# A change to a kernel

A Trainium2 kernel in raw Bass. Each change is traced through the code before it is run; then its result is given, and at the end why.

## The inputs

From the reference program:

~~~python
D_MODEL = 1024
BATCH = 1
SEQ = 256
DEPTH = 2
HEAD_DIM = 64
ROPE_THETA = 10000.0
EPS = 1e-6
Q_BLOCK = 128
A_HEADS = 4
MOBA_BLOCK = 256
MOBA_TOPK = 3
B_HEADS = 8
B_KV_HEADS = 2
WINDOW = 128
C_HEADS = 4
C_HALF = HEAD_DIM // 2
N_BRANCH = 3
D_FF = 2816
CONV_W = 3
A_W = A_HEADS * HEAD_DIM
B_QW = B_HEADS * HEAD_DIM
B_KVW = B_KV_HEADS * HEAD_DIM
C_W = C_HEADS * HEAD_DIM
IN_SIZES = (A_W, A_W, A_W, B_QW, B_KVW, B_KVW, C_W, C_W, C_W, N_BRANCH * D_MODEL)
IN_COLS = sum(IN_SIZES)
SPLIT_POINTS = tuple(np.cumsum(IN_SIZES)[:-1].tolist())
DEPTH_2 = 4
N_MIXERS = 3
RET_HEADS = 4
RET_DK = D_MODEL // RET_HEADS
RET_DV = 2 * RET_DK
RET_CHUNK = 128
GN_EPS = 1e-5
LRU_WIDTH = (5 * D_MODEL) // 4
LRU_BLOCKS = 10
LRU_BLOCK_DIM = LRU_WIDTH // LRU_BLOCKS
CONV_WIDTH = 4
LRU_C = 8.0
MLA_HEADS = 8
MLA_NOPE = 128
MLA_ROPE = 64
MLA_V = 128
MLA_Q_RANK = 384
MLA_KV_RANK = 256
ATTN_BLOCK = 128
D_FF_2 = 4 * D_MODEL
ROPE_BASE = 10000.0
LN_EPS = 1e-5
RMS_EPS = 1e-6
def setup_inputs(seed=0):
    out = dict(first_inputs(seed))
    for name, value in second_inputs(seed + 1).items():
        if name != "x":
            out[name + "_2"] = value
    return out
def setup_inputs(seed=0):
    import zlib
    import numpy as np
    out = dict(_drawn_inputs(seed))
    spreads = {}
    factors = {'qn_a': 8.0,
     'kn_a': 8.0,
     'qn_b': 8.0,
     'kn_b': 8.0,
     'sinks': 7.847,
     'qn_c': 4.759,
     'kn_c': 4.295,
     'subln': 4.365,
     'mlp_norm': 3.463,
     'conv_b': 5.791,
     'ret_gn_g_2': 8.0,
     'lru_conv_b_2': 8.0,
     'lru_b_a_2': 8.0,
     'lru_b_x_2': 8.0,
     'mla_q_norm_2': 8.0,
     'mla_kv_norm_2': 8.0,
     'mla_w_uq_2': 3.663}
    for name, (base, spread) in spreads.items():
        noise = np.random.default_rng([zlib.crc32(name.encode()), seed]).standard_normal(out[name].shape)
        drawn = base * np.exp(spread * noise) if base else spread * noise
        out[name] = __import__('jax').numpy.asarray(drawn.astype(out[name].dtype))
    for name, factor in factors.items():
        out[name] = (out[name] * factor).astype(out[name].dtype)
    return out
~~~

## The kernel

This version passes the check below. Parts that the changes do not touch are left out, as marked.

~~~python
from contextlib import ExitStack
import numpy as np
import concourse.bass as bass
from concourse import mybir
ALU = mybir.AluOpType
ACT = mybir.ActivationFunctionType
F32 = mybir.dt.float32
F32R = mybir.dt.float32r
I32 = mybir.dt.int32
AX = mybir.AxisListType.X
P = 128
S = 256
TT = S // P
D = 1024
DT = D // P
DEPTH = 2
ROWS_DMAS = 5 * DEPTH
HD = 64
EPS = 1e-6
LN_EPS = 1e-5
ALPHA = (2.0 * 4) ** 0.25
A_H, B_H, B_KV, C_H = 4, 8, 2, 4
# ... lines 23 to 39 left out
NBANK, NSUM = 8, 4
# ... lines 41 to 45 left out
C_SS64 = C_CC64 + TT * HD
C_CC32 = C_SS64 + TT * HD
# ... lines 48 to 60 left out
def shape_constants():
# ... lines 62 to 69 left out
    for dim, cc, ss in ((HD, C_CC64, C_SS64), (32, C_CC32, C_SS32)):
# ... lines 71 to 99 left out
class Ring:
# ... lines 101 to 104 left out
    def use(self, width, key=None, at=0):
        if key is not None:
            self.left[key] = [u for r, u in self.latest.items() if r >= width]
        self.width, self.at = width, at
# ... lines 109 to 119 left out
def plan():
    slots, banks, tabs, his = Ring(NSLOT), Ring(NBANK), Ring(1), Ring(1)
    banks.use(NSUM)
# ... lines 123 to 134 left out
    def head(name, weights, ns, out, keys, dmas=1):
        rows(name, 0)
        slot(weights, ns, dmas=dmas)
# ... lines 138 to 140 left out
    for L in range(DEPTH):
        head(f"n1{L}", f"w_in{L}", PAIRS[0], f"qkv{L}", [(6, tt) for tt in range(TT)])
        banks.use(NBANK)
# ... lines 144 to 151 left out
        bank(f"qk{L}", range(7))
        if L == 0:
            bank("par", [0])
        gate([3])
        bank(f"s{L}", range(4))
        gate([4, 5])
        bank(f"s{L}", range(4, 8))
        bank(f"pt{L}", range(4))
        bank(f"y{L}", [0])
        gate([6, 7])
        bank(f"s{L}", range(8, 12))
        bank(f"pt{L}", range(4, 8))
        bank(f"y{L}", [1])
        gate([8, 9])
        bank(f"s{L}", range(12, 16))
        bank(f"pt{L}", range(8, 12))
        bank(f"y{L}", [2])
        bank(f"s{L}", range(16, 20))
        gate([10])
        bank(f"pt{L}", [12, 13])
        bank(f"yt{L}", range(3), True)
        bank(f"y{L}", [3])
        gate([11])
        bank(f"pt{L}", [14, 15])
        bank(f"y{L}", [4])
        banks.use(NSUM, f"att{L}")
        slot(f"w_p{L}", [0])
        bank(f"m{L}", range(4))
        slot(f"w_p{L}", [1, 2])
        bank(f"m{L}", [4, 5])
        bank(f"yt{L}", [3], True)
        slot(f"w_p{L}", [3])
        bank(f"m{L}", [6, 8, 7, 9, 10, 11])
        for f in range(4):
            his.take(f"merged{L}", f)
        slot(f"w_out{L}", range(4))
        head(f"n2{L}", f"up{L}", [(0, i) for i in range(2)], f"uph{L}", range(TT), 2)
        bank(f"up{L}", [(0, 0)])
        his.take(f"hidb{L}", 0)
        for n in range(1, 11):
            slot(f"up{L}", [(n, 0), (n, 1)])
            bank(f"up{L}", [(n, 0)])
            if n == 1:
                bank(f"up{L}", [(0, 1)])
            bank(f"up{L}", [(n, 1)])
            if n < 9:
                slot(f"down{L}", [n])
            his.take(f"hidb{L}", n)
        slot(f"down{L}", range(9, 12))
    def mlp(n):
        head(f"ln{2 * n}", f"w1_{n}", range(2), f"w1h_{n}", range(TT))
        bank(f"w1_{n}", [0])
        his.take(f"hid{n}", 0)
        for s in range(2, 16):
            slot(f"w1_{n}", [s])
            bank(f"w1_{n}", [(s, j) for j in range(2)])
            if s == 2:
                bank(f"w1_{n}", [1])
            if s < 15:
                slot(f"w2_{n}", [s - 1])
        for s in range(1, 16):
            his.take(f"hid{n}", s)
        slot(f"w2_{n}", range(14, 17))
# ... lines 215 to 221 stand in the diff
            slot(k + "w", [c])
            bank(k + "w", [c])
        for c in (10, 12, 14):
            slot(k + "w", [c, c + 1])
            bank(k + "w", [(c, tt) for tt in range(TT)])
        tabs.take(k + "decay", 0, weight=16)
        bank(k + "s", range(4))
# ... lines 229 to 236 stand in the diff
        bank(k + "t", range(2, 8), True)
        slot(k + "wo", range(8))
    def layer_norm(n):
        tabs.take("ln", n, weight=32)
    retention(0)
    layer_norm(0)
    mlp(0)
    layer_norm(1)
    head("ln1", "lw", range(2), "lwh", range(TT))
    banks.use(NBANK)
    slot("lw", [2])
    bank("lw", [2, 0, 1])
    for c in (3, 4):
        slot("lw", [c])
        bank("lw", [c])
    tabs.take("lg", 0, weight=32)
    slot("lw", [5])
    bank("lw", [5])
    bank("lg", range(6))
    slot("lw", [6])
    bank("lw", [6])
    bank("lg", range(6, 10))
    banks.use(NSUM, "lru", 1)
    for c in range(7, 10):
        slot("lw", [c])
        bank("lw", [c])
    for g in range(3):
        his.take("lru", g)
    slot("lwo", range(5))
    layer_norm(2)
    mlp(1)
    layer_norm(3)
    rows("ln3", 0)
    slot("mw", [0, 1])
    bank("mw", [0])
    rows("ln3", 1)
    bank("mw", [1])
    banks.use(NBANK)
    slot("mw", [2], dmas=2)
    bank("mw", [2])
    bank("mc", [0, 1])
    bank("mk", [0])
    for f in range(5):
        his.take("mc", f)
    for i in range(4):
        slot("muq", [i], 3 * 2 * (NOPE + ROPE), dmas=4)
        bank("mq", ([0, 4], [1], [2, 5], [3])[i])
        if i == 0:
            bank("mc", [2])
    slot("mukv", range(2))
    bank("mkv", range(4))
    bank("ms", range(8))
    bank("mkv", [4, 6])
    bank("mp", range(4))
    bank("mkv", [5, 7])
    bank("my", range(2))
    bank("mp", range(4, 8))
    banks.use(NSUM, "mla")
    bank("mt", range(2), True)
    bank("my", range(2, 4))
    bank("mt", range(2, 4), True)
    slot("mwo", range(4))
    layer_norm(4)
# ... lines 300 to 306 left out
def build(nc, I, out):
    slots, banks, tabs, his = plan()
    with ExitStack() as ctx:
# ... lines 310 to 329 left out
        arena = sb("arena", 17408)
        zeros = sb("zeros", 512, dt=mybir.dt.bfloat16)
        bank = [ctx.enter_context(nc.psum_tensor(f"bank{r}", [P, 512], F32)) for r in range(NSUM)]
# ... lines 333 to 349 left out
        mt1 = area(0, 4, 512)
# ... lines 351 to 358 left out
        y1 = xn
# ... lines 360 to 363 left out
        cgv = area(0, 4, 2, S)
        sgl = area(2048, 4, S)
        hq = area(4096, 3, 2, S)
# ... lines 367 to 395 left out
        yT1 = parts(1, 0, 1, 2048, DT, S)
# ... lines 397 to 410 left out
        bank_full = [sem(f"bank_full{r}") for r in range(NBANK)]
        bank_read = [sem(f"bank_read{r}") for r in range(NBANK)]
        names = ("ident_loaded loaded gain_loaded pos_loaded x_loaded0 x_loaded1 rows_loaded grows_loaded tok_loaded zeroed angles_ready softplus_in softplus_exp lam_in lam_exp "
                 "x_squared var_ready std_ready xn_ready qk_squared qk_var qk_std c_scaled roped_ab roped_c "
                 "scores_max probs diff_ready yc_var yc_std yc_ready branches_added merge_added merged acc_full x_ready x_halves "
                 "conv_scaled silu_done hid_ready hid_used relu_done rot_out gn_var gn_std ro_gated "
                 "ry_ready lru_nl lru_gelu lru_exp lru_ratio lru_root lru_product lru_y mcT_ready ckv_squared ckv_var ckv_std cn_ready "
                 "mla_max mla_probs tab_full tab_free hi_out product_ready ln_mean ln_std ln_scaled trig_ready out_ready stored").split()
        V = {n: sem(n) for n in names}
# ... lines 420 to 422 left out
        class Splitter:
# ... lines 424 to 431 left out
            def through(self, u):
                self.upto(u.seq)
# ... lines 434 to 436 left out
        def _(sp):
# ... lines 438 to 463 left out
            for L in range(DEPTH):
# ... lines 465 to 496 left out
                put(slots[f"w_p{L}", 0], rows(of("w_pa"), 0))
                put(slots[f"w_p{L}", 1], rows(of("w_pb"), 0))
                put(slots[f"w_p{L}", 2], rows(of("w_pb"), 256))
                put(slots[f"w_p{L}", 3], rows(of("w_pc"), 0))
                for c in range(4):
                    put(slots[f"w_out{L}", c], rows(of("w_out"), c * 256))
# ... lines 503 to 607 left out
        def _(pe):
# ... lines 609 to 773 left out
            def down(name, s, hid0):
                pe.wait_ge(V["hid_ready"], hid0 + s)
                accumulate(slots[name, s], hidden(s), False, V["hid_used"])
# ... lines 777 to 787 left out
            pe.sem_inc(V["hid_used"], 1)
# ... lines 789 to 815 left out
            for L in range(DEPTH):
# ... lines 817 to 844 left out
                def probs(g, js, first, between=None):
# ... lines 846 to 857 left out
                    for j in range(nh):
                        in_sbuf(f"pt{L}", [js[j]])
                        for tt in range(TT):
                            if g == 0:
                                c = V1A + j * HD
                            elif g < 3:
                                c = V1B + (j % 2) * HD
                            else:
                                c = V1C + ((g - 3) * 2 + j) * HD
                            weighted(o[:, (tt * nh + j) * HD:(tt * nh + j + 1) * HD], pt1[:, g % 2, j, :],
                                     lambda k, c=c: v1[:, k, c:c + HD], tt,
# ... lines 869 to 895 left out
                def y_turned():
                    in_sbuf(f"y{L}", range(3))
                    for i in range(3):
                        transposes(banks[f"yt{L}", i], y1, 2 * i)
# ... lines 900 to 902 left out
                def merged(b, f):
                    ks = ((0, 1), (2, 3, 4, 5), (6, 7))[b]
                    o, end = open_bank(banks[f"m{L}", 4 * b + f])
                    for j in range(2):
                        for k in ks:
                            w, c = tall(slots[f"w_p{L}", k // 2].r), (2 * f + j) * P
                            product(o[:, j * S:(j + 1) * S], lambda i: w[i][:, k % 2, c:c + P],
                                    lambda i: yT1[i][:, k, :], k == ks[0], k == ks[-1],
                                    end if (j, k) == (1, ks[-1]) else None)
                in_sbuf(f"yt{L}", [0])
                arrived(slots[f"w_p{L}", 0])
                for f in range(4):
                    merged(0, f)
                freed(slots[f"w_p{L}", 0])
                in_sbuf(f"yt{L}", [1, 2])
                for c in (1, 2):
                    arrived(slots[f"w_p{L}", c])
# ... lines 920 to 922 left out
                transposes(banks[f"yt{L}", 3], y1, 6)
                merged(1, 2)
                in_sbuf(f"yt{L}", [3])
                arrived(slots[f"w_p{L}", 3])
                merged(2, 0)
                merged(1, 3)
                for c in (1, 2):
                    freed(slots[f"w_p{L}", c])
                for f in range(1, 4):
                    merged(2, f)
                freed(slots[f"w_p{L}", 3])
                sum_banks_left(f"att{L}")
                turned = rms_turned(f"n2{L}", 2 * L + 1)
                project(f"w_out{L}", 4, mrgs, lambda c: pe.wait_ge(V["merged"], L * 4 + (c + 1)), turned)
# ... lines 937 to 1144 left out
        def col(a, n=1):
            return stat[:, a:a + n]
# ... lines 1147 to 1153 left out
        Y_SSQ, Y_VAR, Y_STD, Y_R = 280, 288, 296, 304
# ... lines 1155 to 1161 left out
        def sm(g, k, tt=None, j=None):
# ... lines 1163 to 1198 left out
        def _(act):
# ... lines 1200 to 1208 left out
            for r in range(NBANK):
# ... lines 1210 to 1255 left out
            for L in range(DEPTH):
# ... lines 1257 to 1286 left out
                                last = A(o[:, tt, at:at + n], bank[u.r][:, c0:c0 + n], ACT.Copy)
                            last.then_inc(bank_read[u.r], 1)
                def gate(n):
                    u = banks[f"g{L}", n]
                    full(act, u)
                    copy(gat[:, 2 * n:2 * n + 2, :], bank[u.r][:, :].rearrange("p (a s) -> p a s", s=S), u,
                         func=ACT.Tanh, scale=0.5)
                def turned(js, g):
                    for i, j in enumerate(js):
                        u = banks[f"pt{L}", j]
                        full(act, u)
                        copy(pt1[:, g % 2, i, :], bank[u.r][:, 0:MAP], u)
                def gate_split(n):
                    weights.through(slots[f"w_in{L}", 9 + n])
                gate_split(3)
                gate(0)
                gate_split(4)
                gate(1)
                gate_split(5)
                gate(2)
                for i in range(0, 7, 2):
                    u = banks[f"qk{L}", i]
                    n = 2 if i < 6 else 1
                    full(act, u)
                    copy(qkT[:, 2 * i:2 * i + n, :], bank[u.r][:, 0:n * S].rearrange("p (a s) -> p a s", s=S), u)
                gate_split(6)
                gate(3)
                def softmax(g):
                    exps("scores_max", "probs", g, L * 5 + (g + 1), (HD if g < 3 else 32) ** -0.5, sc1,
                         g in (1, 2))
                gate_split(7)
                softmax(0)
                act.wait_ge(V["lam_in"], L + 1)
                A(col(LAM_E, 2), col(LAM, 2), ACT.Exp).then_inc(V["lam_exp"], 1)
                gate(4)
                gate_split(8)
                gate(5)
                turned((0, 1, 2, 3), 0)
                gate_split(9)
                softmax(1)
                gate(6)
                gate_split(10)
                gate(7)
                turned((4, 5, 6, 7), 1)
                gate_split(11)
                softmax(2)
                gate(8)
                weights.through(slots[f"w_p{L}", 0])
                gate(9)
                turned((8, 9, 10, 11), 2)
                softmax(3)
                weights.through(slots[f"w_p{L}", 1])
                gate(10)
                turned((12, 13), 3)
                softmax(4)
                for i in range(3):
                    hi_part(f"yt{L}", i, yT1)
                gate(11)
                turned((14, 15), 4)
                weights.through(slots[f"w_p{L}", 2])
                act.wait_ge(V["yc_var"], L + 1)
                A(col(Y_STD, 8), col(Y_VAR, 8), ACT.Sqrt).then_inc(V["yc_std"], 1)
                weights.through(slots[f"w_p{L}", 3])
                weights.through(slots[f"w_out{L}", 0])
# ... lines 1351 to 1356 stand in the diff
                for c in range(3):
                    weights.ahead(slots[f"w_out{L}", c])
                rms_norm(f"n2{L}", 2 * L + 1)
                weights.ahead(slots[f"w_out{L}", 3])
                back_copies(f"uph{L}", range(2))
                def step(s, n):
                    for gv in range(2):
                        weights.ahead(slots[f"up{L}", (s, gv)])
                        u = banks[f"up{L}", (s, gv)]
                        full(act, u)
                        for j in range(2):
                            f = gv * FFT + 2 * s + j
                            i = A(cgv[:, 2 * (s % 2) + j, gv, :], bank[u.r][:, j * S:(j + 1) * S], ACT.Identity,
                                  scale=par[:, L, PF_CW + 4 * FFT + f:PF_CW + 4 * FFT + f + 1], bias=par[:, L, PF_CB + f:PF_CB + f + 1])
                        i.then_inc(V["conv_scaled"], 1)
                        if gv:
                            evacuated(act, banks[f"up{L}", (s, 0)])
                            A(sgl[:, 2 * (s % 2):2 * (s % 2) + 2, :], cgv[:, 2 * (s % 2):2 * (s % 2) + 2, 0, :],
                              ACT.Silu).then_inc(V["silu_done"], 1)
                    if 0 < s < 9:
                        weights.ahead(slots[f"down{L}", s])
                    act.wait_ge(V["product_ready"], n + 1)
                    A(hid[0][:, s % 3, :, :], hq[:, s % 3, :, :], ACT.Copy).then_inc(V["hi_out"], 1)
                for s in range(11):
                    step(s, L * 11 + s)
                for s in (9, 10):
                    weights.ahead(slots[f"down{L}", s])
            def copies(name, k, dst, func=ACT.Copy):
                u = banks[name, k]
                full(act, u)
                copy(dst, bank[u.r][:, :].rearrange("p (a s) -> p a s", s=dst.shape[-1]), u, func=func)
            def layer_norm(n, last=False):
                roots_next()
                for tt in range(TT):
                    act.wait_ge(V["ln_mean"], 2 * n + tt + 1)
                    A(lnsq, xn[:, tt, :], ACT.Square, bias=col(LNEG + tt), accum_out=col(LSSQ + tt))
                    act.drain()
                    A(col(LSTD + tt), col(LSSQ + tt), ACT.Sqrt, scale=1.0 / D, bias=col(LEPS)).then_inc(V["ln_std"], 1)
                    if not last:
                        hi_rows(f"ln{n}", tt)
            def mlp(n):
                w1, w2 = f"w1_{n}", f"w2_{n}"
                def step(s, n):
                    weights.ahead(slots[w1, s])
                    if s < 2:
                        u = banks[w1, s]
                        full(act, u)
                        copy(hq[:, s % 3, :, :], bank[u.r][:, :].rearrange("p (a s) -> p a s", s=S), u, func=ACT.Relu)
                    if s > 1:
                        weights.ahead(slots[w2, s - 1])
                    if s > 2:
                        act.wait_ge(V["hid_used"], 1 + 16 + 13 * (n // 16) + s - 2)
                    act.wait_ge(V["product_ready"], 22 + n + 1)
                    A(hid[0][:, s % 3, :, :], hq[:, s % 3, :, :], ACT.Copy).then_inc(V["hi_out"], 1)
                back_copies(f"w1h_{n}", range(2))
                for s in range(16):
                    step(s, 16 * n + s)
                weights.ahead(slots[w2, 15])
            def project(name, n):
                for c in range(n - 1):
                    weights.ahead(slots[name, c])
            def retention(n):
                k = f"r{n}"
                def values(c):
# ... lines 1421 to 1601 left out
        def _(dve):
            T, TS, TTO = nc.vector.tensor_copy, nc.vector.tensor_scalar, nc.vector.tensor_tensor
            STT, RED = nc.vector.scalar_tensor_tensor, nc.vector.tensor_reduce
            def d():
                dve.drain()
# ... lines 1607 to 1611 left out
            def lo_part(name, k, o):
                u = banks[name, k]
                dve.wait_ge(V["hi_out"], his[name, k].uses + 1)
                k = k if isinstance(k, int) else k[1]
                TTO(o[1][:, 2 * k:2 * k + 2, :], bank[u.r][:, :].rearrange("p (a s) -> p a s", s=S),
                    f32(o[0][:, 2 * k:2 * k + 2, :]), ALU.subtract).then_inc(bank_read[u.r], 1)
# ... lines 1618 to 1635 left out
            def rstd(ssq, var, std, r, n, denom, eps, ready, rooted, count):
                TS(col(var, n), col(ssq, n), 1.0 / denom, eps, ALU.mult, ALU.add).then_inc(V[ready], 1)
# ... lines 1638 to 1640 left out
            def rms_norm(name, n):
                half = n % 2 * D
                for tt in range(TT):
# ... lines 1644 to 1647 left out
                    TS(col(N_VAR + tt), col(N_SSQ + tt), 1.0 / D, EPS, ALU.mult, ALU.add).then_inc(V["var_ready"], 1)
# ... lines 1649 to 1665 left out
            def masked_max(name, ms, sc, g, mask, scale, maxed, sink=None):
# ... lines 1667 to 1671 left out
                RED(sm(g, 0, 0), sc[:, g % 2, :, 0:P], AX, ALU.max)
                RED(sm(g, 0, 1), sc[:, g % 2, :, P:MAP], AX, ALU.max)
                d()
                if sink is None:
                    TS(sm(g, 1), sm(g, 0), -scale, None, ALU.mult).then_inc(V[maxed], 1)
                else:
                    TS(sm(g, 0), sm(g, 0), scale, None, ALU.mult)
# ... lines 1679 to 1682 left out
                    TS(sm(g, 1), sm(g, 0), -1.0, None, ALU.mult)
# ... lines 1684 to 1686 left out
            def lo_hidden(h, r):
                dve.wait_ge(V["hi_out"], h.uses + 1)
                TTO(hid[1][:, r, :, :], hq[:, r, :, :], f32(hid[0][:, r, :, :]), ALU.subtract)\
                    .then_inc(V["hid_ready"], 1)
            def angles(s):
# ... lines 1692 to 1697 left out
                if s == 1:
                    d()
                    TS(ang[:, 0:2, :], posf.rearrange("p (o s) -> p o s", o=1).to_broadcast([P, 2, S]),
                       con[:, C_INV:C_INV + 1], None, ALU.mult)
                    for i in (2, 3):
                        TS(ang[:, i, :], posf, con[:, C_INV + i - 1:C_INV + i], None, ALU.mult)
                if s == 2:
                    d()
                    TS(even, ang[:, 0:4:2, :], float(1 / (2 * np.pi)), 0.25, ALU.mult, ALU.add)
                    TS(odd, ang[:, 1:4:2, :], float(1 / (2 * np.pi)), 0.0, ALU.mult, ALU.add)
                if s in (3, 4):
                    d()
                    TS(rows, rows, turn if s == 3 else -turn, None, ALU.add)
# ... lines 1711 to 1714 left out
                if s == 8:
                    d()
                    TS(ang[:, 0:4:2, :], ang[:, 0:4:2, :], float(np.pi / 2), None, ALU.add)
                if s == 9:
                    d()
                    TS(rows, ang, 3.1415925, -3.1415925, ALU.min, ALU.max).then_inc(V["angles_ready"], 1)
            d()
            for L in range(DEPTH):
# ... lines 1723 to 1726 left out
                def heads(k, h0, nh, n, sq):
                    dve.wait_ge(V["qk_squared"], L * 3 + (k + 1))
                    for tt in range(TT):
                        RED(per_head(K_SSQ, h0, nh)[:, tt, :], sq[:, tt, :].rearrange("p (h n) -> p h n", n=n), AX,
                            ALU.add)
                    d()
                    TS(per_head(K_VAR, h0, nh), per_head(K_SSQ, h0, nh), 1.0 / n, EPS, ALU.mult, ALU.add)\
# ... lines 1734 to 1737 left out
                def gate_split(n):
                    weights.through(slots[f"w_in{L}", 9 + n])
                for i, c in enumerate(c for pair in PAIRS for c in pair):
# ... lines 1741 to 1747 left out
                    if i == 4:
                        heads(1, 0, 8, HD, tmab[0][:, :, 0:512])
                        scaled_heads(TTO, QA1, 0, 8, HD)
                    if i == 5:
                        d()
                        gained_heads(TTO, QA1, HD, ((T_QA, 4), (T_KA, 4)))
                    if i == 6:
                        d()
                        turned_heads(TTO, QA1, 8, HD, C_CC64, C_SS64, tmab)
                        d()
                        TTO(qkr[:, :, 0:512], tmab[0][:, :, 0:512], tmab[1][:, :, 0:512], ALU.add)
                    if i == 7:
                        heads(2, 8, 10, HD, sqb)
                        scaled_heads(TTO, QB1, 8, 10, HD)
                    if i == 8:
                        d()
                        gained_heads(TTO, QB1, HD, ((T_QB, 8), (T_KB, 2)))
                gate_split(3)
                d()
                turned_heads(TTO, QB1, 10, HD, C_CC64, C_SS64, tmab)
                d()
                for g in range(2):
                    o = qkr[:, :, 512:1024].rearrange("p t (j g n) -> p t j g n", g=2, n=HD)[:, :, :, g, :]
                    a, b = (tm[:, :, g * 256:(g + 1) * 256].rearrange("p t (j n) -> p t j n", n=HD)
# ... lines 1772 to 1784 left out
                def scores(g):
                    sink = (tokc[:, T_SINK:T_SINK + 8].rearrange("p (v g c) -> p g c v", v=2, g=2)[:, g - 1, :, :]
                            if g in (1, 2) else None)
                    masked_max(f"s{L}", range(4 * g, 4 * g + 4), sc1, g, band if g in (1, 2) else causal,
                               (HD if g < 3 else 32) ** -0.5, "scores_max", sink)
                def divisors(g):
# ... lines 1791 to 1796 left out
                    if g >= 3:
                        r = sm(g, 5).rearrange("p (h c) -> p h c", c=2)[:, :, 0]
                        TTO(r, sm(g, 2).rearrange("p (h c) -> p h c", c=2)[:, :, 0],
                            sm(g, 4).rearrange("p (h c) -> p h c", c=2)[:, :, 1], ALU.mult)
                        d()
                        TS(r, r, col(NLAM), None, ALU.mult)
                        d()
                        for tt in range(TT):
                            c0, c1 = tt * P, (2 * tt + 1) * P
                            for j in range(2):
                                p0, p1 = sc1[:, g % 2, 2 * j, c0:c1], sc1[:, g % 2, 2 * j + 1, c0:c1]
                                last = STT(out=p0, in0=p1, scalar=sm(g, 5, tt, 2 * j), in1=p0, op0=ALU.mult,
                                           op1=ALU.add)
                        last.then_inc(V["diff_ready"], 1)
                def values(g, js):
                    u, nh = banks[f"y{L}", g], len(js)
                    full(dve, u)
                    c = (0, 256, 512, 768, 896)[g]
                    for tt in range(TT):
                        r = sm(g, 4, tt)
                        if g >= 3:
                            r = r.rearrange("p (h c) -> p h c", c=2)[:, :, 0]
                        o = y1[:, tt, c:c + nh * HD].rearrange("p (h n) -> p h n", n=HD)
                        y = bank[u.r][:, tt * nh * HD:(tt + 1) * nh * HD].rearrange("p (h n) -> p h n", n=HD)
                        if g in (1, 2):
                            for v in range(2):
                                b = y1[:, tt, 256 + 256 * v + 128 * (g - 1):256 + 256 * v + 128 * g]
                                last = TTO(b.rearrange("p (h n) -> p h n", n=HD), y[:, v:4:2, :],
                                           spread(r, nh, HD)[:, v:4:2, :], ALU.mult)
                        else:
                            last = TTO(o, y, spread(r, nh, HD), ALU.mult)
                    last.then_inc(bank_read[u.r], 1)
                scores(0)
                T(col(SUBG + 32), con[:, C_LAM + L:C_LAM + L + 1])
                d()
                TTO(col(PROD, 64), tokc[:, T_L:T_L + 64], tokc[:, T_L + 64:T_L + 128], ALU.mult)
                TS(col(SUBG + 33), col(SUBG + 32), -1.0, 1.0, ALU.mult, ALU.add)
                d()
                RED(col(LAM, 2), col(PROD, 64).rearrange("p (a n) -> p a n", a=2), AX, ALU.add)\
                    .then_inc(V["lam_in"], 1)
                TS(tokc[:, T_SUB:T_SUB + 64], tokc[:, T_SUB:T_SUB + 64], col(SUBG + 33), None, ALU.mult)
                gate_split(7)
                divisors(0)
                scores(1)
                dve.wait_ge(V["lam_exp"], L + 1)
                TTO(col(NLAM), col(LAM_E + 1), col(LAM_E), ALU.subtract)
                d()
                TTO(col(NLAM), col(NLAM), col(SUBG + 32), ALU.subtract)
                gate_split(8)
                values(0, (0, 1, 2, 3))
                gate_split(9)
                divisors(1)
                scores(2)
                values(1, (4, 5, 6, 7))
                gate_split(11)
                divisors(2)
                scores(3)
                values(2, (8, 9, 10, 11))
                weights.through(slots[f"w_p{L}", 0])
                divisors(3)
                scores(4)
                values(3, (12, 13))
                divisors(4)
                for i in range(3):
# ... lines 1861 to 1874 stand in the diff
                    full(dve, u)
                    STT(out=(mt1 if b else mrg)[:, f, :],
                        in0=gat[:, 8 * b + 2 * f:8 * b + 2 * f + 2, :].rearrange("p a s -> p (a s)"), scalar=1.0,
# ... lines 1878 to 1884 stand in the diff
                for tt in range(TT):
                    TTO(yc[tt], yc[tt], spread(col(Y_R + 4 * tt, 4), 4, HD), ALU.mult)
                d()
                for tt in range(TT):
                    last = TTO(yc[tt], yc[tt], tokc[:, T_SUB:T_SUB + 64].rearrange("p (o n) -> p o n", o=1)
                               .to_broadcast([P, 4, HD]), ALU.mult)
                last.then_inc(V["yc_ready"], 1)
                gated(0, 2)
                gated(0, 3)
                weights.through(slots[f"w_p{L}", 3])
                def lo_merged(f):
                    dve.wait_ge(V["hi_out"], his[f"merged{L}", f].uses + 1)
# ... lines 1897 to 1920 stand in the diff
                rms_norm(f"n2{L}", 2 * L + 1)
                weights.ahead(slots[f"w_out{L}", 3])
                def step(s, n):
                    for gv in range(2):
                        weights.ahead(slots[f"up{L}", (s, gv)])
                        u = banks[f"up{L}", (s, gv)]
                        dve.wait_ge(V["conv_scaled"], n * 2 + (gv + 1))
                        for sh in (1, 2):
                            for j in range(2):
                                y = cgv[:, 2 * (s % 2) + j, gv, sh:S]
                                f = gv * FFT + 2 * s + j
                                i = STT(out=y, in0=bank[u.r][:, j * S:(j + 1) * S - sh],
                                        scalar=par[:, L, PF_CW + (2 - sh) * 2 * FFT + f:PF_CW + (2 - sh) * 2 * FFT + f + 1], in1=y,
                                        op0=ALU.mult, op1=ALU.add)
# ... lines 1935 to 1945 stand in the diff
                for s in range(11):
                    step(s, L * 11 + s)
                    if L == 0:
                        angles(s)
                for s in (9, 10):
                    weights.ahead(slots[f"down{L}", s])
            def copies(name, k, dst):
                u = banks[name, k]
                full(dve, u)
                T(dst, bank[u.r][:, :].rearrange("p (a s) -> p a s", s=dst.shape[-1])).then_inc(bank_read[u.r], 1)
            def layer_norm(n, last=False):
                dve.wait_ge(V["tab_full"], tabs["ln", n].fills)
                for tt in range(TT):
                    dve.wait_ge(V["acc_full"], 8 + 2 * n + tt + 1)
                    STT(out=xn[:, tt, :], in0=x[:, tt, :], scalar=ALPHA, in1=acc[:, tt, :], op0=ALU.mult, op1=ALU.add,
                        accum_out=col(LSUM + tt))
                    d()
                    TS(col(LNEG + tt), col(LSUM + tt), -1.0 / D, None, ALU.mult).then_inc(V["ln_mean"], 1)
                    d()
                    STT(out=x[:, tt, :], in0=xn[:, tt, :], scalar=col(LNEG + tt), in1=tab[:, 0:D], op0=ALU.add, op1=ALU.mult)
                    dve.wait_ge(V["ln_std"], 2 * n + tt + 1)
                    nc.vector.reciprocal(col(LR + tt), col(LSTD + tt))
                    d()
                    for h in range(HALVES):
                        c = slice(h * 512, (h + 1) * 512)
                        STT(out=x[:, tt, c], in0=x[:, tt, c], scalar=col(LR + tt), in1=tab[:, D + h * 512:D + (h + 1) * 512],
                            op0=ALU.mult, op1=ALU.add).then_inc(V["out_ready" if last else "ln_scaled"], 1)
                    if not last:
                        lo_rows(f"ln{n}", tt)
                dve.drain().then_inc(V["tab_free"], 1)
            def mlp(n):
                w1, w2 = f"w1_{n}", f"w2_{n}"
                def step(s):
                    if s != 2:
                        weights.ahead(slots[w1, s])
                    h = hq[:, s % 3, :, :]
                    if s < 2:
                        evacuated(dve, banks[w1, s])
                        TTO(h, h, h, ALU.mult).then_inc(V["product_ready"], 1)
                    else:
                        for j in range(2):
                            u = banks[w1, (s, j)]
                            full(dve, u)
                            RED(h[:, j, :], bank[u.r][:, :].rearrange("p (i s) -> p s i", i=2), AX, ALU.add)\
                                .then_inc(bank_read[u.r], 1)
                        d()
                        STT(out=h, in0=h, scalar=0.0, in1=h, op0=ALU.max, op1=ALU.mult).then_inc(V["product_ready"], 1)
                        if s == 2:
                            weights.ahead(slots[w1, s])
                    if s > 1:
                        weights.ahead(slots[w2, s - 1])
                    lo_hidden(his[f"hid{n}", s], s % 3)
                for s in range(16):
                    step(s)
                weights.ahead(slots[w2, 15])
            def project(name, n):
                for c in range(n - 1):
                    weights.ahead(slots[name, c])
            def softplus():
                TS(col(SPZ, LT), parg[:, G_LAM:G_LAM + LT], -1.0, None, ALU.mult)
                d()
                TTO(col(SPA, LT), parg[:, G_LAM:G_LAM + LT], col(SPZ, LT), ALU.max).then_inc(V["softplus_in"], 1)
                dve.wait_ge(V["softplus_exp"], 1)
                TS(col(SPZ2, LT), col(SPE, LT), 2.0, None, ALU.add)
# ... lines 2010 to 2016 left out
                TS(col(SPQ, LT), col(SPZ2, LT), 1 / 17, 1 / 15, ALU.mult, ALU.add)
                for n in (13, 11, 9, 7, 5, 3, 1):
# ... lines 2019 to 2021 left out
                    TS(col(SPQ, LT), col(SPQ, LT), 1 / n, None, ALU.add)
                d()
                TTO(col(SPQ, LT), col(SPQ, LT), col(SPZ, LT), ALU.mult)
                TS(col(SPE, LT), parg[:, G_LAM:G_LAM + LT], -1.0, 0.0, ALU.mult, ALU.max)
                d()
                TS(col(SPQ, LT), col(SPQ, LT), 8.0, None, ALU.mult)
                TS(col(SPE, LT), col(SPE, LT), 4.0, None, ALU.mult)
                TS(parg[:, G_BA:G_BA + 2 * LT], parg[:, G_BA:G_BA + 2 * LT], 0.5, None, ALU.mult)
# ... lines 2030 to 2053 left out
            def retention(n):
# ... lines 2055 to 2093 left out
                for h in range(RH):
# ... lines 2095 to 2103 left out
                    TS(col(LVAR, 2), col(MV, 4).rearrange("p (t c) -> p t c", c=2)[:, :, 1], LN_EPS, None, ALU.add)\
# ... lines 2105 to 2108 left out
                    for tt, u in enumerate(us):
                        TS(ro[:, tt, h * RDV:(h + 1) * RDV], bank[u.r][:, :], col(MV + 2 * tt), col(LR + tt),
# ... lines 2111 to 2212 left out
            def normed(i, c0, n):
                dve.wait_ge(V["ckv_squared"], i + 1)
                TS(col(C_VAR + 2 * i, 2), col(C_SSQ + 2 * i, 2), 1.0 / n, EPS, ALU.mult, ALU.add).then_inc(V["ckv_var"], 1)
# ... lines 2216 to 2218 left out
                for tt in range(TT):
                    last = TS(mcn[:, tt, c0:c0 + n], mc[:, tt, c0:c0 + n], col(C_R + 2 * i + tt), None, ALU.mult)
# ... lines 2221 to 2250 left out
                full(dve, u)
                T(mv[:, 1, g * 512:(g + 1) * 512], bank[u.r][:, :]).then_inc(bank_read[u.r], 1)
            def mla_out(g):
                for tt in range(TT):
                    u = banks["my", 2 * g + tt]
                    full(dve, u)
                    TTO(y2[:, tt, g * 512:(g + 1) * 512].rearrange("p (h n) -> p h n", n=P),
                        bank[u.r][:, :].rearrange("p (h n) -> p h n", n=P), spread(sm(g, 4, tt), 4, P), ALU.mult)\
                        .then_inc(bank_read[u.r], 1)
            def mla_divisors(g):
                dve.wait_ge(V["mla_probs"], g + 1)
                nc.vector.reciprocal(sm(g, 4), sm(g, 2))
                d()
            mla_max(0)
            mla_max(1)
            values_out(0)
            mla_divisors(0)
            for j in range(4):
                u = banks["mp", j]
                full(dve, u)
                T(pt2[:, 0, j, :], bank[u.r][:, 0:MAP]).then_inc(bank_read[u.r], 1)
            values_out(1)
            mla_out(0)
            weights.ahead(slots["muq", 3])
            mla_divisors(1)
            for i in range(2):
                lo_part("mt", i, yT2)
            mla_out(1)
            weights.ahead(slots["mukv", 0])
            weights.ahead(slots["mukv", 1])
            weights.ahead(slots["mwo", 0])
            for i in range(2, 4):
                lo_part("mt", i, yT2)
            for c in range(1, 3):
                weights.ahead(slots["mwo", c])
            layer_norm(4)
            weights.ahead(slots["mwo", 3])
            mlp(2)
            layer_norm(5)
            weights.ahead(slots["w2_2", 16])
            retention(1)
            layer_norm(6)
            weights.ahead(slots["r1wo", 7])
            mlp(3)
            layer_norm(7, True)
        @block.gpsimd
        def _(pool):
            TTO, T, TS = nc.gpsimd.tensor_tensor, nc.gpsimd.tensor_copy, nc.gpsimd.tensor_scalar
            for L in range(DEPTH):
                pool.wait_ge(V["c_scaled"], L + 1)
                pool.wait_ge(V["tok_loaded"], (L + 1) * (16 * 12))
                scaled_heads(TTO, QC1, 18, 16, 32)
                pool.drain()
                gained_heads(TTO, QC1, 32, ((T_QC, 8), (T_KC, 8)))
                pool.drain()
                turned_heads(TTO, QC1, 16, 32, C_CC32, C_SS32, tmc)
                pool.drain()
                TTO(qkr[:, :, 1152:1664], tmc[0], tmc[1], ALU.add).then_inc(V["roped_c"], 1)
                for f in range(4):
                    evacuated(pool, banks[f"m{L}", 4 + f])
                    TTO(mrg[:, f, :], mrg[:, f, :], mt1[:, f, :], ALU.add).then_inc(V["branches_added"], 1)
                def gated(s, n, used):
                    pool.wait_ge(V["hid_used"], used)
                    evacuated(pool, banks[f"up{L}", (s, 1)])
# ... lines 2315 to 2321 stand in the diff
                c, s = tm[:, 2 * (n % 2), :], tm[:, 2 * (n % 2) + 1, :]
                TTO(out1, c[:, 0:S], s[:, S:2 * S], ALU.subtract)
                TTO(out2, c[:, S:2 * S], s[:, 0:S], ALU.add).then_inc(V["rot_out"], 1)
            def retention(n):
                for c in range(8):
                    o = rq if c < 4 else rk
                    rotate(banks[f"r{n}w", c], (0, 11)[n] + c, rtm, o[:, 2 * (c % 4), :], o[:, 2 * (c % 4) + 1, :])
            retention(0)
            retention(1)
_INS = """x attn_norm w_in qn_a kn_a qn_b kn_b sinks qn_c kn_c lam_q1 lam_k1 lam_q2 lam_k2 subln w_pa w_pb w_pc
w_out mlp_norm w_up conv_w conv_b w_down positions_2 ret_w_in_2 ret_gn_g_2 ret_w_o_2 lru_w_in_2 lru_conv_w_2
lru_conv_b_2 lru_w_a_2 lru_b_a_2 lru_w_x_2 lru_b_x_2 lru_lam_2 lru_w_o_2 mla_w_in_2 mla_q_norm_2 mla_kv_norm_2
mla_w_uq_2 mla_w_ukv_2 mla_w_o_2 ln_g_2 ln_b_2 mlp_w1_2 mlp_w2_2""".split()
def kernel(**inputs):
    import concourse.bacc as bacc
    from concourse.bass_utils import run_bass_kernel_spmd
    nc = bacc.Bacc("TRN2", target_bir_lowering=False, num_devices=1, dynamic_dma_scratch_size=1024)
    arrays = {f"in_{n}": np.ascontiguousarray(inputs[n]) for n in _INS}
    arrays["in_consts"], arrays["in_decay"] = shape_constants()
    aps = {n[3:]: nc.dram_tensor(n, a.shape, mybir.dt.from_np(a.dtype), kind="ExternalInput").ap()
           for n, a in arrays.items()}
    out = nc.dram_tensor("out", (1, S, D), F32, kind="ExternalOutput").ap()
    build(nc, aps, out)
    r = run_bass_kernel_spmd(nc, [arrays], core_ids=[0])
    return r.results[0]["out"]
~~~

## The check

Each version is built for the chip and then run in the instruction-level simulator with its race detector on. The run must end, and the outputs must be finite and agree with the reference within bounds. A version can fail by a data race, a semaphore race, a deadlock, NaN or inf, wrong values, a read of memory that it has not written, or a refusal by the build. The simulator fills memory that was never written with NaN and refuses most reads of bytes that still belong to an earlier tile.

## Change 1, to the kernel above

~~~diff
--- before.py
+++ after.py
@@ -215,7 +215,7 @@
     def retention(n):
         k = f"r{n}"
         head("ln5" if n else "x0", k + "w", (8, 9), k + "w", [(8, tt) for tt in range(TT)])
-        banks.use(NBANK)
+        banks.use(NBANK, None, 0 if n else NBANK - 1)
         if n == 0:
             bank("par", [1])
         for c in range(8):
@@ -229,8 +229,7 @@
         for h in range(4):
             bank(k + "o", [2 * h, 2 * h + 1])
             if h == 3:
-                last = banks[k + "o", 7].r
-                banks.use(NSUM, k, last + 1 if last < NSUM else 0)
+                banks.use(NSUM, k)
                 bank(k + "t", range(2), True)
             slot(k + "w", [16 + 2 * h, 17 + 2 * h])
             bank(k + "w", [(16 + 2 * h, tt) for tt in range(TT)])
@@ -1351,6 +1350,8 @@
                 hi_part(f"yt{L}", 3, yT1)
                 weights.through(slots[f"w_out{L}", 1])
                 for f in range(4):
+                    if f > 1:
+                        weights.through(slots[f"w_out{L}", f])
                     act.wait_ge(V["merge_added"], L * 4 + (1 + f))
                     A(mrgs[0][:, 2 * f:2 * f + 2, :], mrg[:, f, :].rearrange("p (a s) -> p a s", s=S), ACT.Copy, scale=0.5)\
                         .then_inc(V["hi_out"], 1)
@@ -1861,14 +1862,7 @@
                     lo_part(f"yt{L}", i, yT1)
                 weights.through(slots[f"w_p{L}", 1])
                 values(4, (14, 15))
-                d()
-                yc = [y1[:, tt, 768:1024].rearrange("p (h n) -> p h n", n=HD) for tt in range(TT)]
-                for tt in range(TT):
-                    TTO(mt1[:, 3, tt * C_H * HD:(tt + 1) * C_H * HD], y1[:, tt, 768:1024], y1[:, tt, 768:1024], ALU.mult)
-                d()
-                RED(col(Y_SSQ, 8), mt1[:, 3, :].rearrange("p (h n) -> p h n", n=HD), AX, ALU.add)
-                d()
-                TS(col(Y_VAR, 8), col(Y_SSQ, 8), 1.0 / HD, EPS, ALU.mult, ALU.add).then_inc(V["yc_var"], 1)
+                weights.through(slots[f"w_p{L}", 2])
                 evacuated(dve, banks[f"g{L}", 11])
                 def gated(b, f):
                     u = banks[f"m{L}", 4 * b + f]
@@ -1878,7 +1872,14 @@
                         in1=bank[u.r][:, :], op0=ALU.add, op1=ALU.mult).then_inc(bank_read[u.r], 1)
                 gated(0, 0)
                 gated(0, 1)
-                weights.through(slots[f"w_p{L}", 2])
+                d()
+                yc = [y1[:, tt, 768:1024].rearrange("p (h n) -> p h n", n=HD) for tt in range(TT)]
+                for tt in range(TT):
+                    TTO(mt1[:, 3, tt * C_H * HD:(tt + 1) * C_H * HD], y1[:, tt, 768:1024], y1[:, tt, 768:1024], ALU.mult)
+                d()
+                RED(col(Y_SSQ, 8), mt1[:, 3, :].rearrange("p (h n) -> p h n", n=HD), AX, ALU.add)
+                d()
+                TS(col(Y_VAR, 8), col(Y_SSQ, 8), 1.0 / HD, EPS, ALU.mult, ALU.add).then_inc(V["yc_var"], 1)
                 dve.wait_ge(V["yc_std"], L + 1)
                 nc.vector.reciprocal(col(Y_R, 8), col(Y_STD, 8))
                 d()
@@ -1897,24 +1898,32 @@
                     STT(out=mrgs[1][:, 2 * f:2 * f + 2, :], in0=mrg[:, f, :].rearrange("p (a s) -> p a s", s=S),
                         scalar=0.5, in1=f32(mrgs[0][:, 2 * f:2 * f + 2, :]), op0=ALU.mult, op1=ALU.subtract)\
                         .then_inc(V["merged"], 1)
-                def added(f):
+                def gated_last(f):
                     dve.wait_ge(V["branches_added"], L * 4 + (1 + f))
                     gated(2, f)
+                def added(f):
+                    gated_last(f)
                     d()
+                    summed(f)
+                def summed(f):
                     TTO(mrg[:, f, :], mrg[:, f, :], mt1[:, f, :], ALU.add).then_inc(V["merge_added"], 1)
                 gated(1, 0)
                 gated(1, 1)
+                lo_part(f"yt{L}", 3, yT1)
                 weights.through(slots[f"w_out{L}", 0])
-                lo_part(f"yt{L}", 3, yT1)
                 gated(1, 2)
                 added(0)
                 gated(1, 3)
                 lo_merged(0)
                 weights.through(slots[f"w_out{L}", 1])
-                for f in range(1, 4):
-                    added(f)
-                    if f > 1:
-                        lo_merged(f - 1)
+                added(1)
+                gated_last(2)
+                lo_merged(1)
+                summed(2)
+                weights.through(slots[f"w_out{L}", 2])
+                lo_merged(2)
+                added(3)
+                weights.through(slots[f"w_out{L}", 3])
                 lo_merged(3)
                 for c in range(3):
                     weights.ahead(slots[f"w_out{L}", c])
@@ -1935,11 +1944,11 @@
                             if sh == 1:
                                 d()
                         i.then_inc(bank_read[u.r], 1)
-                    if s == 0:
-                        dve.wait_ge(V["hid_used"], 1 + 8 * L)
+                    if s == 10:
+                        dve.wait_ge(V["hid_used"], 9 + 8 * L)
                         dve.wait_ge(V["silu_done"], n + 1)
                         d()
-                        TTO(hq[:, 0, :, :], sgl[:, 0:2, :], cgv[:, 0:2, 1, :], ALU.mult).then_inc(V["product_ready"], 1)
+                        TTO(hq[:, 1, :, :], sgl[:, 0:2, :], cgv[:, 0:2, 1, :], ALU.mult).then_inc(V["product_ready"], 1)
                     if 0 < s < 9:
                         weights.ahead(slots[f"down{L}", s])
                     lo_hidden(his[f"hidb{L}", s], s % 3)
@@ -2315,7 +2324,7 @@
                     pool.wait_ge(V["silu_done"], n + 1)
                     TTO(hq[:, s % 3, :, :], sgl[:, 2 * (s % 2):2 * (s % 2) + 2, :],
                         cgv[:, 2 * (s % 2):2 * (s % 2) + 2, 1, :], ALU.mult).then_inc(V["product_ready"], 1)
-                for s in range(1, 11):
+                for s in range(10):
                     gated(s, L * 11 + s, 1 + 8 * L + max(s - 2, 0))
             def rotate(u, n, tm, out1, out2):
                 evacuated(pool, u)
~~~

### Trace

1. The hunks, in order.
 - Plan, retention: the bank ring starts at 7 for n=0 and at 0 for n=1.
 - Plan, h==3: `banks.use(NSUM, k)` replaces the start computed from `last`.
 - ACT: `weights.through` of w_out 2 and 3 enters the merge loop.
 - DVE: the yc square-sum block (`mt1[:,3]`, Y_SSQ, Y_VAR, `yc_var`) moves after `gated(0,1)`, and the w_p2 split moves before `gated(0,0)`.
 - DVE merge tail: `added` is split into `gated_last` and `summed`. `lo_part` of yt3 swaps with the w_out0 split, and w_out 2 and 3 splits are added.
 - DVE up step: the vector product moves from s=0 (`hq[:,0]`) to s=10 (`hq[:,1]`).
 - Pool: `range(1, 11)` becomes `range(10)`.

2. Retention banks at n=0. With start 7, par takes bank 7, w0..7 take 0..7, and the six w of 10, 12 and 14 take 0..5. Then s takes 6,7,0,1; o0,o1 take 2,3; w 4,5; o2,o3 6,7; w 0,1; o4,o5 2,3; w 4,5; o6,o7 6,7. So `last` is 7 and the old formula would also give 0. At n=1 there is no par and the start is 0, so the sequence is the same. `use` still stores the latest users of banks 4..7 in `left[k]`. The n=0 rotation is now the one n=1 had.

3. Can par at bank 7 meet a sum still unread in banks 4..7? In the plan, par follows `head("x0", ...)`, whose two (8, tt) banks need both rows of x. Those rows derive from the sums. TensorE matmuls start and complete in program order, so a par transpose issued after the head follows that read. The PE retention lines are left out; nothing printed contradicts the plan order.

4. Pool and DVE product. For s=0..9 Pool waits `hid_used` for 1+8L+max(s-2,0): 1 at s=0, 4 at s=5, 8 at s=9 (L=0). DVE at s=10 waits 9+8L, which is what Pool's formula gave for s=10. Buffers: 10%3=1 gives `hq[:,1]`, and 10%2=0 gives `sgl[:,0:2]` and `cgv[:,0:2,1]`. All match ACT's indices.

5. Can the increments of `product_ready` by two engines swap? DVE reaches s=10 only after `lo_hidden` of s=9, which waits `hi_out`; ACT gives that after `product_ready >= n+1`, so Pool's s=9 increment has landed. Pool's first of L=1 waits `evacuated` of up (0,1), which DVE reads after its own s=10 product. The total stays 11 per layer, as `22 + n + 1` in `mlp` needs.

6. Overwriting `hq[:,0]` at L=1, s=0 from Pool: its last readers under that name are ACT's copy and DVE's `lo_hidden` of s=9. Pool waits `silu_done` n+1 and the bank read of (0,1), both later on those in-order queues. The DVE product keeps its `d()` after the conv STTs and its `silu_done` wait. Blocking DVE at s=10 on `hid_used` adds no cycle, since `lo_hidden(10)` needed the same product.

7. The yc block. Its leading `d()` moves with it, so `values(4)` is drained before the squares. `gated(0,0)` and `gated(0,1)` write `mrg[0]` and `mrg[1]`, not the scratch `mt1[:,3]`; `gated(1,3)`, which does write that, comes later. ACT waits `yc_var` after `through(w_p2)`. DVE's earlier `through(w_p2)` needs ACT's half, and ACT comes to that before its wait. PE needs only m0..m3, four banks, before m4, so DVE's m0 and m1 arrive without anything from yc. No cycle.

8. Splits of w_out. ACT at f=2 splits w_out2 after the copies of f=0 and 1. DVE has by then only `lo_merged(1)` to wait for, which ACT's f=1 copy satisfies. ACT's f=2 copy needs `merge_added` of f=2, given by `summed(2)`, which stands before DVE's `through(w_out2)`. The f=3 pair repeats this: `added(3)` waits for no ACT copy of f=3. If w_out2 reuses w_p2 and w_out3 reuses w_p3, PE frees them after m7 and m11, whose banks DVE's earlier gated reads release. The slot count is left out, but the printed order closes for four or more. `lo_part` of yt3 before the w_out0 split waits ACT's `hi_part`, which precedes ACT's `through(w_out1)`.

9. The merge tail, f=2. Before: `gated(2, f)`, then `d()`, then the TTO. After:
 - `gated_last(2)`: an STT writes `mt1[:,2,:]` and increments `bank_read`.
 - `lo_merged(1)`: `dve.wait_ge(V["hi_out"], ...)`, then an STT on `mrg[:,1,:]`.
 - `summed(2)`: a TTO reads `mrg[:,2,:]` and `mt1[:,2,:]`.
 Is there still a drain or a wait between the write and read of `mt1[:,2,:]`? `gated` and `lo_merged` stand complete, and neither holds `d()`. For f=0, 1 and 3, `added` keeps it.

10. Does the `hi_out` wait order them? It waits for ACT's copy of `merged` 1, which depends on `merge_added` of f=1, given by `summed(1)` before `gated_last(2)` was issued. So it can already be satisfied and says nothing of the STT on `mt1[:,2,:]`. That STT's own increment, `bank_read`, is not awaited by DVE before the TTO. `branches_added` covers Pool's writes, not that STT.

11. Does the intervening STT close it? The Trainium skill's VectorE page says that a same-engine read after write without a semaphore can read stale data, and that one intervening DVE op removed the staleness in its measurement. That is a timing observation, not an ordering. The kernel's own practice does not lean on it: `TTO(col(PROD, 64)...)`, `TS(col(SUBG + 33)...)`, `d()`, `RED(...PROD...)` has an op in between and still drains. So do the yc[0], yc[1] pair and the conv loop's `if sh == 1: d()`. A detector that wants a drain or a semaphore finds neither here.

12. The other f: `added(3)` follows `lo_merged(2)` and drains inside. `lo_merged(f)` reads `mrg[:,f,:]` written by `summed(f)` through `merge_added`, ACT and `hi_out`, a full chain. Only f=2 is open, in both layers.

13. Weighing. The bank rotation, product move and weight splits close. The open place is `summed(2)` reading `mt1[:,2,:]` after `gated_last(2)` with no drain. The values may well come out right, because an op lies between, but the detector is expected to report an unordered write and read of the same SBUF bytes in layer 0. The forecast is a data race; the remaining doubt is whether the detector accepts the intervening instruction.

Verdict before the run: it fails with a data race (chance of passing: 23 in 100).

### Result

The version failed with a data race.

~~~text
RaceCondition: Single-core race (core 0)
READ(arena) without proper synchronization with prior op WRITE(arena) which is DVE instruction #190, but this READ is only synchronized with DVE instructions through #189.
Prior Instruction I-16606 : DVE TensorScalarPtr wait:S[bank_full3]>=13 out=[dt.float32@arena_set+1024:[[17408, 128], [1, 512]]] in=[dt.float32@arena_set+16384:[[17408, 128], [1, 512]], 1, dt.float32@bank3_set:[[512, 128], [1, 512]]] op0=AluOpType.add reverse0=False op1=AluOpType.mult reverse1=False apply_transpose=False is_tensor_scalar_addr=False is_scalar_tensor_tensor=True is_tensor_tensor_scan=False negate_second_output=False  update:S[bank_read3]++1
Current Instruction I-16609 : DVE TensorTensor out=[dt.float32@arena_set+8960:[[17408, 128], [1, 512]]] in=[dt.float32@arena_set+8960:[[17408, 128], [1, 512]], dt.float32@arena_set+1024:[[17408, 128], [1, 512]]] op=AluOpType.add  update:S[merge_added]++1
~~~

## Trying a fix

Step 9 found it. Write #190 (I-16606) at `arena_set+1024` is the `mt1[:, 2, :]` of `gated_last(2)`; I-16609, updating `merge_added`, is the read in `summed(2)`, ordered only through #189. A DVE drain between them is missing; `added` keeps its own.

~~~diff
--- before.py
+++ after.py
@@ -1920,4 +1920,5 @@
                 gated_last(2)
                 lo_merged(1)
+                d()
                 summed(2)
                 weights.through(slots[f"w_out{L}", 2])
~~~

The drain stands after `gated_last(2)` and `lo_merged(1)` and before `summed(2)`, as `added` has it for the other three values of `f`, and serves both layers. It adds no wait on another engine, so no cycle, and takes no space. The remaining doubt is a fault hidden behind this early stop: the `par` transpose in bank 7 or the moved product, whose orders rest partly on left-out lines. Chance of passing: 86 in 100.

The patched version passed the check.

The run confirms that one drain before `summed(2)` satisfies the detector and that the order closes without deadlock; the patched version was not run on a chip. It cures the fault and keeps the new order of the change; it gives back only the drain that `f` = 2 had lost. A `d()` right after `gated_last(2)` would also order the pair. The bank rotation and the moved product passed with the rest, not alone.

## Why change 1 failed

The deciding rule is the detector's: on one engine a read after a write needs between them a drain, or a wait on a semaphore whose increment is ordered after the write. The VectorE page agrees that such a read needs synchronization. That page also measured one intervening DVE op removing the staleness, so harm on a chip is unclear; not run. Before the change `added` drained for every f it served, 1 to 3 in the loop and 0 before it.

The trace in hindsight. The forecast was right. Step 9 decided it; steps 10 and 11 rightly refused the `hi_out` wait and the intervening STT as ordering. The result settles step 13's doubt: the detector does not accept an intervening instruction as synchronization. Step 3 rested on left-out PE lines, and step 8 on an unprinted slot count; the patched version keeps those changes and passed the same check.

To carry over. When a helper that drains between a write and a read is split so that other work can go between, check that every caller of the pieces still has, between the write and the read, a drain or a wait on a semaphore whose increment is ordered after the write; for the detector, an instruction in between or a wait on an earlier result is neither.
